# A change to a kernel

A Trainium2 kernel in Tile. Each change is traced through the code before it is run; then its result is given, and at the end why.

## The inputs

From the reference program:

~~~python
D_MODEL = 1024
BATCH = 1
SEQ = 2048
DEPTH = 1
GRID_W = 64
CTX_LEN = 256
N_MIXERS = 3
MIX_SHORTCONV = 0
MIX_HYENA = 1
MIX_ATTN = 2
CONV_W = 3
EPS = 1e-6
HY_ORDER = 2
HY_EMB = 33
HY_BANDS = (HY_EMB - 1) // 2
HY_FILTER_HIDDEN = 64
HY_FAST_DECAY = 0.3
HY_SLOW_DECAY = 1.5
HY_TARGET = 1e-2
HEAD_DIM = 128
N_Q_HEADS = D_MODEL // HEAD_DIM
N_KV_HEADS = 2
Q_PER_KV = N_Q_HEADS // N_KV_HEADS
AXIS_DIM = HEAD_DIM // 2
ROPE_THETA = 10000.0
Q_BLOCK = 128
N_EXPERTS = 16
EC_CAPACITY_FACTOR = 2
D_EXPERT = D_MODEL
kernel_name = "hybrid_conv_hyena_gqa_ec_moe_dit"
_drawn_inputs = setup_inputs
def setup_inputs(seed: int = 0) -> dict:
    key = jax.random.key(seed)
    ks = iter(jax.random.split(key, 40))
    D, F = D_MODEL, D_EXPERT
    nA, nB, nC = (len(_layers_of(k)) for k in range(N_MIXERS))
    QKV = (N_Q_HEADS + 2 * N_KV_HEADS) * HEAD_DIM
    def nrm(shape, s):
        return jax.random.normal(next(ks), shape, jnp.float32) * s
    return {
        "x": nrm((BATCH, SEQ, D), 1.0),
        "c": nrm((BATCH, D), 1.0),
        "ctx": nrm((BATCH, CTX_LEN, D), 1.0),
        "c_ctx": nrm((D,), 1.0),
        "ada_w": nrm((DEPTH, D, 6 * D), 0.5 * D ** -0.5),
        "ada_b": nrm((DEPTH, 6 * D), 0.01),
        "norm_g": 1.0 + nrm((DEPTH, 2, D), 0.02),
        "sc_w_in": nrm((nA, D, 3 * D), D ** -0.5),
        "sc_conv": nrm((nA, CONV_W, D), CONV_W ** -0.5),
        "sc_w_out": nrm((nA, D, D), D ** -0.5),
        "hy_w_in": nrm((nB, D, (HY_ORDER + 1) * D), D ** -0.5),
        "hy_conv": nrm((nB, CONV_W, (HY_ORDER + 1) * D), CONV_W ** -0.5),
        "hy_f_w1": nrm((nB, HY_EMB, HY_FILTER_HIDDEN), HY_EMB ** -0.5),
        "hy_f_b1": nrm((nB, HY_FILTER_HIDDEN), 0.02),
        "hy_f_w2": nrm((nB, HY_FILTER_HIDDEN, HY_FILTER_HIDDEN), HY_FILTER_HIDDEN ** -0.5),
        "hy_f_b2": nrm((nB, HY_FILTER_HIDDEN), 0.02),
        "hy_f_w3": nrm((nB, HY_FILTER_HIDDEN, 2 * HY_ORDER * D), HY_FILTER_HIDDEN ** -0.5),
        "hy_sin_freq": 1.0 + nrm((nB, HY_FILTER_HIDDEN), 0.02),
        "hy_skip": nrm((nB, HY_ORDER, D), 1.0),
        "hy_w_out": nrm((nB, D, D), D ** -0.5),
        "at_w_qkv": nrm((nC, D, QKV), D ** -0.5),
        "at_q_g": 1.0 + nrm((nC, HEAD_DIM), 0.02),
        "at_k_g": 1.0 + nrm((nC, HEAD_DIM), 0.02),
        "at_w_o": nrm((nC, N_Q_HEADS * HEAD_DIM, D), (N_Q_HEADS * HEAD_DIM) ** -0.5),
        "moe_router": nrm((DEPTH, D, N_EXPERTS), D ** -0.5),
        "moe_w_gate": nrm((DEPTH, N_EXPERTS, D, F), D ** -0.5),
        "moe_w_up": nrm((DEPTH, N_EXPERTS, D, F), D ** -0.5),
        "moe_w_down": nrm((DEPTH, N_EXPERTS, F, D), F ** -0.5),
    }
def setup_inputs(seed=0):
    import zlib
    import numpy as np
    out = dict(_drawn_inputs(seed))
    spreads = {}
    factors = {'ada_b': 3.664, 'norm_g': 4.03}
    for name, (base, spread) in spreads.items():
        noise = np.random.default_rng([zlib.crc32(name.encode()), seed]).standard_normal(out[name].shape)
        drawn = base * np.exp(spread * noise) if base else spread * noise
        out[name] = jnp.asarray(drawn.astype(out[name].dtype))
    for name, factor in factors.items():
        out[name] = (out[name] * factor).astype(out[name].dtype)
    return out
~~~

## The kernel

This version passes the check below. Parts that the changes do not touch are left out, as marked.

~~~python
from contextlib import ExitStack
import concourse.bass as bass
import concourse.tile as tile
from concourse import mybir
from concourse._compat import with_exitstack
F32 = mybir.dt.float32
F32R = mybir.dt.float32r
BF = mybir.dt.bfloat16
I32 = mybir.dt.int32
U16 = mybir.dt.uint16
AF = mybir.ActivationFunctionType
ALU = mybir.AluOpType
AX = mybir.AxisListType
PSUM = bass.MemoryType.PSUM
P = 128
D = 1024
L = 2048
E = 16
CAP = 256
KD = D // P
NB = L // P
NQ = 4
QT = L // NQ
EPS = 1e-6
LOW = 14
N_HI = 8
N_LO = 7
NF = 2
FEW = 21
LOW_FEW = 13
N_FEW = (4, 3)
N_DMA = NB - 3
N_FOUR = N_DMA // 4 * 4
N_GROUP = 7
AHEAD = 3, 4
PLAIN = 8
def dram(src, offset, ap):
    return bass.AP(tensor=src.tensor, offset=src.offset + offset, ap=ap)
@with_exitstack
def block_kernel(ctx: ExitStack, tc, x, c, ada_w, ada_b, norm_g, w_in, conv, w_out, router, wg, wu, wd, out):
    nc = tc.nc
    ctx.enter_context(tc.manual_schedule())
    consts = ctx.enter_context(tc.tile_pool(name="consts", bufs=1))
    wpool = ctx.enter_context(tc.tile_pool(name="weights", bufs=1))
    mm = ctx.enter_context(tc.tile_pool(name="mm", bufs=6, space=PSUM))
    tp = ctx.enter_context(tc.tile_pool(name="tp", bufs=2, space=PSUM))
    small = ctx.enter_context(tc.tile_pool(name="small", bufs=2))
    n_raw, n_split = 3, 8
    vscr = tc.dram_tile([P, KD, L], F32, name="vscr")
# ... lines 50 to 56 stand in the diff
    nc.vector.tensor_scalar(identf, jp, 0.0, None, op0=ALU.is_equal)
    ones_f = consts.tile([P, P], F32, name="ones_f")
    nc.vector.memset(ones_f, 1.0)
    spacer = consts.tile([1, 1], F32, name="spacer")
    mhalf = consts.tile([P, 1], F32, name="mhalf")
    nc.gpsimd.memset(mhalf, -0.5)
    def row_cols(name, parts, eng=nc.sync):
        t = consts.tile([P, P], F32, name=name)
        nc.gpsimd.memset(t, 0.0)
        r = 0
        for src, offset, n in parts:
            eng.dma_start(t[r:r + n], dram(src, offset, [[P, n], [1, P]]))
            r += n
        return t, r
    def to_cols(name, t, r):
        pt = tp.tile([P, P], F32, name="prow", tag="tp")
        nc.tensor.transpose(pt, t, identf)
        cols = consts.tile([P, r], F32, name=name)
        nc.vector.tensor_copy(cols, pt[:, 0:r])
        return cols
    c_col = to_cols("c_col", *row_cols("c_row", [(c, 0, 8)]))
    s_col = consts.tile([P, 8], F32, name="s_col")
    nc.scalar.activation(s_col, c_col, AF.Exp, scale=-1.0)
    nc.vector.tensor_scalar(s_col, s_col, 1.0, None, op0=ALU.add)
    nc.vector.reciprocal(s_col, s_col)
    nc.vector.tensor_mul(s_col, s_col, c_col)
    A1 = consts.tile([P, 8], F32, name="A1")
    sh1 = consts.tile([P, 8], F32, name="sh1")
    g2b = consts.tile([P, D], F32, name="g2b")
    affh = consts.tile([P, 2, E, 8], F32, name="aff")
    affq = consts.tile([P, 4, 2, NF, 8], F32, name="affq")
# ... lines 88 to 90 left out
    parts = identf.rearrange("p (b h e) -> p h b e", b=4, h=2)
# ... lines 92 to 94 left out
    def constants(scratch):
        before = consts.tile([P, P], BF, name="before")
        nc.vector.tensor_scalar(before, jp, 0.0, None, op0=ALU.is_gt)
# ... lines 98 to 125 left out
        mult = consts.tile([P, 5], F32, name="mult")
        nc.gpsimd.iota(mult, pattern=[[4, 5]], base=1, channel_multiplier=0, allow_small_or_imprecise_dtypes=True)
        yield
        nc.vector.tensor_scalar(mult, mult, repf, None, op0=ALU.add)
        stepq = consts.tile([P, N_FEW[0] + N_FEW[1], 3], F32, name="stepq")
        biasq = consts.tile([P, N_FEW[0] + N_FEW[1], 2], F32, name="biasq")
        for i in range(N_FEW[0] + N_FEW[1]):
# ... lines 133 to 138 left out
            nc.gpsimd.tensor_scalar(biasq[:, i], mult[:, 3:5], -st, 0.5 * unit, op0=ALU.mult, op1=ALU.add)
# ... lines 140 to 148 left out
        bias = consts.tile([P, N_HI + N_LO, 2], F32, name="bias")
        for i in range(N_HI + N_LO):
# ... lines 151 to 154 left out
            for j in range(2):
                nc.gpsimd.memset(bias[:, i, j:j + 1], 0.5 * (float(1 << LOW) if i < N_HI else 1.0) - (j + 2) * st)
# ... lines 157 to 172 left out
        return before, ones_b, tri, slot_r, step, bias, need, zero1, cnts, aux, same, quick
    pieces, n_load, n_high, n_done = [], 6, 6, 6
    ws_of = {}
    def add_piece(src, offset, ap, shape):
        pieces.append((src, offset, ap, shape))
# ... lines 178 to 182 left out
    def load_piece(i):
        src, offset, ap, shape = pieces[i]
# ... lines 185 to 190 left out
        load_by[0].dma_start(t, dram(src, offset, ap))
        raws[i] = t
    load_end = [6]
    def load_here(t):
        nonlocal n_load
        i = n_load
        src, offset, ap, shape = pieces[i]
        nc.sync.dma_start(t, dram(src, offset, ap))
        raws[i] = t
        extra.append(i)
# ... lines 201 to 214 left out
    def split_low(i, eng=None, part=0, n=1):
# ... lines 216 to 219 left out
        s = slice(part * w, (part + 1) * w)
        (eng or nc.vector).tensor_sub(t[:, 1, ..., s], raw[..., s], t[:, 0, ..., s].bitcast(F32))
        if part == n - 1:
            raws.pop(i)
# ... lines 224 to 227 left out
    def split_to(i, eng=None):
        while n_done <= min(i, len(pieces) - 1):
            split_low(n_done, eng)
# ... lines 231 to 234 left out
    for m, ct in [(0, 0)] * 6 + [x for u in units for x in u]:
        add_piece(w_in, m * D + ct * P, [[3 * D, P], [3 * D * P, KD], [1, P]], [KD, P])
    w_o = [add_piece(w_out, k * P * D, [[D, P], [1, D]], [D]) for k in range(KD)]
    w_moe = {}
    def add_moe(m, e, h):
        for kk in range(KD // 2):
            for mm_ in (m if isinstance(m, tuple) else (m,)):
                w_moe[mm_, e, h, kk] = add_piece((wg, wu, wd)[mm_], (e * D + 2 * kk * P) * D + h * QT,
                                                 [[D, P], [P * D, 2], [1, QT]], [2, QT])
# ... lines 244 to 249 left out
    def rstd_of(src, junk, eng=None):
        ss = small.tile([P, 2], F32, name="ss", tag="ss", bufs=4)
        if eng:
            eng.scalar_tensor_tensor(junk, src, 1.0, src, op0=ALU.mult, op1=ALU.mult, accum_out=ss[:, 0:1])
        else:
            nc.scalar.activation(junk, src, AF.Square, accum_out=ss[:, 0:1])
        nc.gpsimd.tensor_scalar(ss[:, 1:2], ss[:, 0:1], 1.0 / D, EPS, op0=ALU.mult, op1=ALU.add)
# ... lines 257 to 259 left out
    def keys_of(tile_, pS, low):
        n = pS.shape[1]
        part = tile_("part", I32, 2 * n).rearrange("p (h n) -> p h n", h=2)
        nc.vector.tensor_scalar(part[:, 0], pS.bitcast(I32), low, low, op0=ALU.logical_shift_right,
                                op1=ALU.logical_shift_left)
        nc.vector.tensor_scalar(part[:, 1], pS.bitcast(I32), (1 << low) - 1, None, op0=ALU.bitwise_and)
        keys = tile_("keys", F32, 2 * n).rearrange("p (h n) -> p h n", h=2)
        nc.vector.tensor_copy(keys, part)
# ... lines 268 to 276 left out
    def search_few(scratch, keys, work):
# ... lines 278 to 280 left out
        for part in range(2):
            key = keys[:, 0]
            if part:
                nc.vector.scalar_tensor_tensor(key, key, found[0], keys[:, 1], op0=ALU.add, op1=ALU.add)
            unit = 1.0 if part else float(1 << LOW_FEW)
            first_it = part * N_FEW[0]
            neg, nb = zero1, biasq[:, first_it]
            for i in range(N_FEW[part]):
                it, last = first_it + i, i == N_FEW[part] - 1
                st = unit * float(FEW) ** (N_FEW[part] - 1 - i)
                cnt = small_tile("cntq", 2, 5)
                for j in (3, 4, 0, 1, 2):
                    hit = scratch(j, n)
                    if j < 3:
                        nc.vector.scalar_tensor_tensor(hit, key, neg, stepq[:, it, j:j + 1].to_broadcast([P, n]),
                                                       op0=ALU.add, op1=ALU.is_ge, accum_out=cnt[:, j:j + 1])
                    else:
                        with nc.allow_low_precision(reason="integers up to 256"):
                            nc.scalar.activation(hit, key, AF.Sign, bias=nb[:, j - 3:j - 2],
# ... lines 300 to 304 left out
                pc = tp.tile([P, 20], F32, name="pc", tag="tp")
                nc.tensor.matmul(pc, sameq, each.rearrange("p o j -> p (o j)"), start=True, stop=True)
                if not last:
                    nbase = small_tile("nbase", n=2)
                    nc.vector.tensor_scalar(nbase, biasq[:, it + 1], neg, None, op0=ALU.add)
# ... lines 310 to 312 left out
                if not last:
                    nb = small_tile("nb", n=2)
                    nc.vector.scalar_tensor_tensor(nb, hd[:, 20:21].to_broadcast([P, 2]), -st, nbase, op0=ALU.mult,
                                                   op1=ALU.add)
                nn = small_tile("neg", 4)
                nc.vector.tensor_scalar(nn, hd[:, 20:21], -st, neg, op0=ALU.mult, op1=ALU.add)
                neg = nn
            found.append(neg)
        return bits_of(*found)
    def spread(thr, pick_):
        pT = tp.tile([P, P], F32, name="pT", tag="tp")
        nc.tensor.transpose(pT, thr.to_broadcast([P, P]), identf)
# ... lines 325 to 327 left out
    with tc.tile_pool(name="mix", bufs=1) as mix, ExitStack() as ctx_mixd:
        def b4(name, shape=[P, D]):
            return mix.tile(shape, F32, name=name, tag="b4", bufs=4)
        def hl_tile(shape, dt=F32R, name="hl"):
            return mix.tile(shape, dt, name=name, tag="hl", bufs=19)
# ... lines 333 to 340 left out
        def junk_tile():
            return m2("junk", D, BF)
# ... lines 343 to 346 left out
        B11, T1, T2, B21, T3, B22, T4, B12 = range(N_GROUP + 1)
        def load_x(q, b0=0, b1=4):
            xq.setdefault(q, [])
            pair_ = None
            for b in range(b0, b1):
                if q == 1:
                    pair_ = big_tile([P, 2, D], F32, "xt") if b % 2 == 0 else pair_
                    t = pair_[:, b % 2]
                else:
                    t = b4("xt")
                nc.sync.dma_start(t, x[0, q * QT + b * P:q * QT + (b + 1) * P, :])
                xq[q].append(t)
        def norm_x(q, b, eng=None, r=None):
            t = xq[q][b]
            r = r or rstd_of(t, junk_tile())
            if eng is nc.scalar:
# ... lines 363 to 366 left out
        def turn_x(q, k):
            pt = pt_hl[q, k] = tp.tile([P, QT], F32, name="pt", tag="tp")
            for b in range(4):
                nc.tensor.transpose(pt[:, b * P:(b + 1) * P], xq[q][b][:, k * P:(k + 1) * P], identf)
        def scale_x(q, k):
            pt, full = pt_hl.pop((q, k)), m2("full")
            t = hl[q, k] = hl_tile([P, 2, QT])
            nc.scalar.activation(t[:, 0], pt, AF.Identity, scale=A1[:, k:k + 1], bias=sh1[:, k:k + 1])
            nc.scalar.activation(full, pt, AF.Identity, scale=A1[:, k:k + 1], bias=sh1[:, k:k + 1])
# ... lines 376 to 379 left out
        def to_hl(q, k):
            turn_x(q, k)
            pt, j = pt_hl.pop((q, k)), k % 4
            if k < 4:
                fulls[j] = b4("fb", [P, 2, QT])
            full = fulls[j][:, k // 4]
            t = hl[q, k] = hl_tile([P, 2, QT])
            nc.scalar.activation(t[:, 0], pt, AF.Identity, scale=A1[:, k:k + 1], bias=sh1[:, k:k + 1])
            nc.scalar.activation(full, pt, AF.Identity, scale=A1[:, k:k + 1], bias=sh1[:, k:k + 1])
# ... lines 389 to 393 left out
        def load_ada_cols(g):
            k0, n = groups[g]
            ada_t[g] = []
            for r in range(0, KD, 2):
                t = hl_tile([P, 2, 2, n * P], F32)
                ada_t[g].append(t)
                for j in range(2):
                    nc.sync.dma_start(t[:, j], dram(ada_w, (r + j) * P * 6 * D + k0 * P,
                                                    [[6 * D, P], [D, 2], [1, n * P]]))
        def ada_row(g, r):
            return ada_t[g][r // 2][:, r % 2].rearrange("p h c -> p (h c)")
        def ada_cols(g, r0, r1):
            for r in range(r0, r1):
# ... lines 407 to 412 left out
                else:
                    nc.vector.scalar_tensor_tensor(ada_a[g], ada_row(g, r), s_col[:, r:r + 1], ada_a[g],
                                                   op0=ALU.mult, op1=ALU.add)
            if r1 == KD:
                ada_t.pop(g)
        pcols = {}
        def ada_mm(g, v, col):
            n, new = groups[g][1], g not in pcols
            if new:
                pcols[g] = tp.tile([P, 2, n], F32, name="pcol", tag="tp")
# ... lines 423 to 427 left out
        def ada_sum(g):
            ada_mm(g, ada_a.pop(g), ones_f[:, 0:1])
        def ada_fix(g, j):
            k = groups[g][0] + j
            s = slice(k, k + 1)
            nc.scalar.activation(sh1[:, s], pcols[g][:, 0, j:j + 1], AF.Identity, bias=bsh_col[:, s])
            nc.scalar.activation(A1[:, s], pcols[g][:, 1, j:j + 1], AF.Identity, bias=A0[:, s], scale=g0_col[:, s])
            if j == groups[g][1] - 1:
                pcols.pop(g)
        def in_mm(ps, q, W, k):
            t = hl[q, k]
            for m in range(3):
                wh, wl = W(k, m)
                nc.tensor.matmul(ps[m], wh, t[:, 0], start=(k == 0), stop=False)
                nc.tensor.matmul(ps[m], wl, t[:, 0], start=False, stop=False)
            for m in range(3):
                nc.tensor.matmul(ps[m], W(k, m)[0], t[:, 1], start=False, stop=(k == KD - 1))
        def in_out(ps, q, ct):
            pb, pc, pv = ps
            last = q == NQ - 1
            n = QT + 1 if last else QT
            cs = m2("cs")
            nc.scalar.activation(cs, pc, AF.Copy)
            u = m2("u", QT + 3)
            nc.gpsimd.tensor_copy(u[:, 0:2], carry[:, ct, 0:2])
            nc.vector.tensor_mul(u[:, 2:2 + QT], cs, pv)
            if last:
                nc.gpsimd.memset(u[:, QT + 2:QT + 3], 0.0)
            y = m2("y", QT + 1)
            nc.scalar.activation(y[:, 0:n], u[:, 1:1 + n], AF.Copy, scale=cw[1][:, ct:ct + 1])
            nc.vector.scalar_tensor_tensor(y[:, 0:n], u[:, 0:n], cw[0][:, ct:ct + 1], y[:, 0:n],
                                           op0=ALU.mult, op1=ALU.add)
            nc.vector.scalar_tensor_tensor(y[:, 0:n], u[:, 2:2 + n], cw[2][:, ct:ct + 1], y[:, 0:n],
                                           op0=ALU.mult, op1=ALU.add)
            nc.vector.tensor_mul(y[:, 1:n], y[:, 1:n], pb[:, 0:n - 1])
            t0 = q * QT
            if q:
                nc.gpsimd.tensor_mul(y[:, 0:1], y[:, 0:1], carry[:, ct, 2:3])
                nc.gpsimd.dma_start(vscr[:, ct, t0 - 1:t0 - 1 + n], y[:, 0:n])
            else:
                nc.gpsimd.dma_start(vscr[:, ct, 0:n - 1], y[:, 1:n])
# ... lines 469 to 503 stand in the diff
        def W_chan(ct):
            return lambda k, m: tuple(w_pair[m, k // 4][:, j, k % 4, ct * P:(ct + 1) * P] for j in range(2))
        def load_w(g):
            for m in range(3):
                if g == 0:
                    w_raw[m, 0] = wpool.tile([P, 4, 2 * P], F32, name="raw", tag="raw", bufs=n_raw)
                elif g == 2:
                    w_raw[m, 1] = hl_tile([P, 4, 2 * P], F32)
                nc.sync.dma_start(w_raw[m, g // 2][:, 2 * (g % 2):2 * (g % 2) + 2],
                                  dram(w_in, 2 * g * P * 3 * D + m * D, [[3 * D, P], [3 * D * P, 2], [1, 2 * P]]))
        def part_w(g, m):
            return w_pair[m, g // 2], w_raw[m, g // 2], slice(2 * (g % 2), 2 * (g % 2) + 2)
        def high_w(g, ms=range(3)):
            for m in ms:
                if g % 2 == 0:
                    w_pair[m, g // 2] = wpool.tile([P, 2, 4, 2 * P], F32R, name="ws", tag="ws", bufs=n_split)
                t, raw, s = part_w(g, m)
                nc.scalar.activation(t[:, 0, s], raw[:, s], AF.Copy)
        def low_w(g, m):
            t, raw, s = part_w(g, m)
            nc.vector.tensor_sub(t[:, 1, s], raw[:, s], t[:, 0, s].bitcast(F32))
        def wake(n):
            t = mm.tile([P, QT], F32, name="pm", tag="mm")
            for i in range(n):
                nc.tensor.transpose(t[:, 0:P], xq[0][0][:, 0:P], identf)
        def keep(k, full):
            nc.gpsimd.dma_start(fscr[0][(B11, B21)[k // 4], k % 4], full)
        def mm_pair(i, k):
            in_mm(pair[i], 0, W_chan(i), k)
        load_x(0)
# ... lines 534 to 537 left out
        vrow, nr = row_cols("v_row", [(ada_b, 0, 16), (norm_g, 0, 8), (conv, 0, 24)], nc.gpsimd)
        rs = [rstd_of(xq[0][b], junk_tile(), nc.vector if b % 2 else None) for b in range(3)]
        norm_x(0, 0, nc.scalar, rs[0])
        rs.append(rstd_of(xq[0][3], junk_tile(), nc.vector))
# ... lines 542 to 548 left out
        nc.vector.scalar_tensor_tensor(A0, bsc_col, 1.0, g0_col, op0=ALU.add, op1=ALU.mult)
# ... lines 550 to 577 left out
            mm_pair(0, k)
            turn_x(0, k + 1)
            full = scale_x(0, k + 1)
            if more_g:
                ada_cols(g + 1, 1, 5)
            low_x(0, k + 1, full)
            keep(k + 1, full)
            mm_pair(1, k)
            if more_g:
                turn_x(0, k + 2)
                high_w(g + 1)
                ada_cols(g + 1, 5, KD)
            else:
                for b in range(4):
                    norm_x(1, b, None if b % 2 else nc.scalar, rs[b])
            mm_pair(0, k + 1)
            if g < 2:
                load_ada_cols(g + 2)
                load_w(g + 2)
            if g == 1:
                load_x(1)
            if more_g:
                ada_sum(g + 1)
                low_w(g + 1, 0)
            else:
                in_out(pair[0], 0, 0)
                to_hl(1, 0)
            mm_pair(1, k + 1)
        to_hl(1, 1)
        to_hl(1, 2)
        load_end[0] = len(pieces)
# ... lines 609 to 621 stand in the diff
            if t + 1 < KD:
                ada_load(g, t + 1, eng)
        rows_F = {}
        def full_x(q, k, dst):
            pt = pt_hl.pop((q, k))
            nc.scalar.activation(dst, pt, AF.Identity, scale=A1[:, k:k + 1], bias=sh1[:, k:k + 1])
        def save_full(j):
            t = hl_tile([P, 2, QT], F32, "fx")
            for h in range(2):
                turn_x(2, j + 4 * h)
                full_x(2, j + 4 * h, t[:, h])
            for h in range(2):
                nc.gpsimd.dma_start(fscr[1][(B11, B21)[h], j], t[:, h])
        def load_other(ps_, j):
            rows_F[j] = hl_tile([P, 2, QT], F32, "fy")
            for h in range(2):
                nc.sync.dma_start(rows_F[j][:, h], fscr[ps_][(B11, B21)[h], j])
        grp, full_of, big_of = [{}, {}], {}, {}
        def home(ps_, g, j):
            if g in (T1, T2, T3, T4, B12):
                if j % 2 == 0:
                    big_of[ps_, g] = big_tile([P, 2, 2, QT], name="tg")
                t = big_of[ps_, g][:, j % 2]
            else:
                t = hl_tile([P, 2, QT], name="tg")
            grp[ps_][g, j] = t
            return t
        def first_sums(j):
            f, lo = fulls.pop(j), rows_F.pop(j)
            t = tsum[j] = wide("tsum", [P, 2, QT])
# ... lines 652 to 658 left out
        def first_split(j):
            t, t1 = tsum.pop(j), home(0, T1, j)
# ... lines 661 to 664 left out
        def rstd_to(q, b):
            rstds[q, b] = rstd_of(xq[q][b], hl_tile([P, D], BF, "junk"))
        def save_other(j):
            hi = hi_of[j] = hl_tile([P, 2, QT], F32, "fx")
# ... lines 669 to 671 left out
        def save_sums(j):
            lo = lo_of[j] = rows_F.pop(j)
# ... lines 674 to 682 left out
        def save_last(j):
            hi, lo = hi_of.pop(j), lo_of.pop(j)
# ... lines 685 to 688 left out
        def load_full(s):
            if s < len(halves):
                ps_, g, i = halves[s]
                full_of[s] = b4("fu", [P, 2, QT])
                nc.sync.dma_start(full_of[s], fscr[ps_][g, 2 * i:2 * i + 2].rearrange("j p t -> p j t"))
        def split_full(s):
            ps_, g, i = halves[s]
            f = full_of.pop(s)
# ... lines 697 to 711 left out
        def piece_done(i):
            nonlocal n_high, n_done
            raws.pop(i)
# ... lines 715 to 717 left out
        jobs = [(u, i) for u in range(len(units)) for i in range(4 if u == PLAIN else N_GROUP)]
# ... lines 719 to 725 left out
        def make_block(u, i):
            a, b = first_s + 2 * u, first_s + 2 * u + 1
            t = blk[u, i] = hl_tile([P, 2, KD // 2, P], name="sb")
# ... lines 729 to 741 left out
            elif i == 1:
                nc.vector.tensor_sub(raw_half(b, 0), raw_half(b, 0), raw_half(a, 0))
            elif i == 3:
                nc.vector.tensor_sub(raw_half(a, 0), raw_half(b, 1), raw_half(b, 0))
            elif i == 4:
                nc.vector.tensor_sub(raw_half(b, 0), raw_half(a, 1), raw_half(b, 0))
                piece_done(a)
            elif i == 6:
# ... lines 750 to 757 left out
        def at(n, f):
            later.setdefault(n, []).append(f)
# ... lines 760 to 768 left out
        def conv_rest(ps_, ct, c, v):
            n = 2 * QT + ps_
            nc.vector.scalar_tensor_tensor(c[:, 0:n], v[:, 0:n], cw[0][:, ct:ct + 1], c[:, 0:n],
                                           op0=ALU.mult, op1=ALU.add)
            nc.vector.scalar_tensor_tensor(c[:, 0:n], v[:, 2:2 + n], cw[2][:, ct:ct + 1], c[:, 0:n],
                                           op0=ALU.mult, op1=ALU.add)
            if not ps_:
                nc.vector.tensor_copy(carry[:, ct, 0:2], v[:, n:n + 2])
        def conv_gate(ps_, ct, gate):
            n = 2 * QT + ps_
            c = convs.pop(ct)
# ... lines 780 to 786 left out
        def behind_unit(u, n, x, y):
            (m, ct), (_, ct2) = units[u]
            ps_ = int(u > PLAIN)
            if m == 0:
                at(n + 1, lambda: conv_gate(ps_, ct, x))
                at(n + 2, lambda: conv_gate(ps_, ct2, y))
            else:
                convs[ct] = x
                at(n + 1, lambda: conv_start(ps_, ct, x, y))
                at(n + 2, lambda: conv_tap(ps_, ct, x, y))
                at(n + 3, lambda: conv_rest(ps_, ct, x, y))
        q0, q1 = slice(2, 2 + QT), slice(2 + QT, 2 + 2 * QT)
        def unit_step(u, i, st, n):
# ... lines 800 to 803 left out
            product(o, blk.pop((u, i)), [gs[i, j] for j in range(KD // 2)], i in (0, 1, 3), True)
# ... lines 805 to 807 left out
            if i in (0, 1, 2, 4, 6):
                dst = {0: (x, q0), 1: (y, q1), 2: (x, q1), 4: (y, q0), 6: (y, q0)}[i]
                nc.scalar.activation(dst[0][:, dst[1]], o, AF.Copy)
            if i in (3, 4, 5):
                at(n + 1, lambda: nc.vector.tensor_add(*((x[:, q0], x[:, q0], o), (y[:, q1], y[:, q1], y[:, q0]),
                                                         (x[:, q1], x[:, q1], o))[i - 3]))
            elif i == 6:
                behind_unit(u, n, x, y)
        def plain_step(u, i, st, n):
# ... lines 817 to 822 left out
            if i > 3:
                blk.pop((u, i % 4))
            if i % 2:
                dst = st["xy"[i // 2 % 2]]
                nc.scalar.activation(dst[:, q1 if i > 3 else q0], st["o"], AF.Copy)
# ... lines 828 to 853 left out
                        first_split(3)
                        load_full(1)
                        load_full(2)
                        load_full(3)
                else:
                    if k in (4, 5, 7):
                        refill((4, 5, 7).index(k))
                    if k in (4, 6, 7):
                        make_to((4, 6, 7).index(k))
            pend = (ps, 1, ct)
        for k in range(4):
            grp[0][B22, k] = hl[1, k + 4]
        n0, n1 = N_GROUP * PLAIN, N_GROUP * PLAIN + 8
        prog = [(u, i) for u in range(len(units)) for i in range(8 if u == PLAIN else N_GROUP)]
        n_steps = len(prog)
        at(0, lambda: in_out(*pend))
        for n in range(3):
            at(n + 1, lambda s=3 + n: split_full(s))
        for n in range(4):
            at(4, lambda b=n: load_x(2, b, b + 1))
            at(6 + n, lambda b=n: rstd_to(2, b))
            at(8 + n, lambda b=n: norm_x(2, b, None, rstds.pop((2, b))))
            at(13 + n, lambda j=n: save_full(j))
            at(16, lambda b=n: load_x(3, b, b + 1))
            at(18 + n, lambda b=n: rstd_to(3, b))
            at(20 + n, lambda b=n: norm_x(3, b, None, rstds.pop((3, b))))
            at(22 + 4 * n, lambda j=n: load_other(1, j))
            at(24 + 4 * n, lambda j=n: save_other(j))
            at(25 + 4 * n, lambda j=n: save_sums(j))
            at(27 + 4 * n, lambda j=n: save_last(j))
# ... lines 884 to 894 stand in the diff
        def some_constants():
            if not made:
                try:
                    next(consts_of)
                except StopIteration as e:
                    made.append(e.value)
        for n in range(4, 44):
            at(n, some_constants)
        def router_in():
            nc.sync.dma_start(rt, dram(router, 0, [[E, P], [E * P, KD], [1, E]]))
        def router_split():
            nc.scalar.activation(rts[:, :, 0], rt, AF.Copy)
            nc.vector.tensor_sub(rts[:, :, 1], rt, rts[:, :, 0].bitcast(F32))
            for t in made[0][8]:
                nc.vector.tensor_copy(t, made[0][7].to_broadcast([P, 4]))
        at(44, router_in)
        at(48, router_split)
        bc = {}
        def out_load(tb):
            vb_of[tb] = hl_tile([P, KD, P], F32)
            nc.sync.dma_start(vb_of[tb], vscr[:, :, tb * P:(tb + 1) * P])
        def out_split(tb):
            vb = vb_of.pop(tb)
            vh = hl_tile([P, KD, P])
            vl = hl_tile([P, KD, P])
            nc.scalar.activation(vh, vb, AF.Copy)
            nc.vector.tensor_sub(vl, vb, vh.bitcast(F32))
            vs_of[tb] = vh, vl
        vb_of, vs_of = {}, {}
        W_LOADS, W_SPLITS = (3, 2), {3: 0, 1: 2, 0: 3}
        for n, (u, i) in enumerate(prog):
            if i == 0:
                st = {}
            if n < n0:
                make_to(min(n + AHEAD[0], n0 + 3))
            elif n < n1:
                make_to(max(n0 + 3, n - 1))
            else:
                make_to(n - 4 + AHEAD[1])
            for f in later.pop(n, []):
                f()
# ... lines 936 to 943 stand in the diff
            if left in W_LOADS:
                load_here(hl_tile([P, D], F32, "wr"))
            if left in W_SPLITS:
                split_to(w_o[W_SPLITS[left]])
            if left == 1:
                out_split(0)
                out_load(1)
        before, ones_b, tri, slot_r, step, bias, need, zero1, cnts, aux, same, quick = made[0]
        g1b, A2b, sh2b = bc[2], bc[4], bc[3]
        split_to(w_o[5])
        for n in sorted(later):
            for f in later[n]:
                f()
        chan.close()
        mixd = ctx_mixd.enter_context(tc.tile_pool(name="mixd", bufs=1, reuse_waits="tile"))
        def m2(name, n=QT, dt=F32):
            return mixd.tile([P, n], dt, name=name, tag="m2", bufs=5)
        n_xt = [0]
        def b4(name, shape=[P, D]):
            n_xt[0] += name == "xt"
            if name == "xt" and n_xt[0] % 3:
                return mixd.tile(shape, F32, name=name, tag="xt", bufs=2)
            return hl_tile(shape, F32, name)
        junk = mixd.tile([P, D], BF, name="junk")
        xt_of, u_of, ps_of, pl_of, hT_, ex_of, ss_of, r_of, pt_of = ({} for _ in range(9))
        def half(h):
            return slice(h * QT, (h + 1) * QT)
        def out_load_x(tb):
            xt_of[tb] = b4("xt")
            nc.sync.dma_start(xt_of[tb], x[0, tb * P:(tb + 1) * P, :])
# ... lines 974 to 984 left out
        def out_res(tb, h, soon=None):
            if h == 0:
                u_of[tb] = b4("u")
                ss_of[tb] = small.tile([P, 4], F32, name="ss", tag="ss", bufs=4)
            xt, u, ss, s = xt_of[tb], u_of[tb], ss_of[tb], half(h)
            if soon:
# ... lines 991 to 994 left out
                nc.vector.tensor_mul(gA, ps_of[tb][h], g1b[:, s])
# ... lines 996 to 998 left out
            nc.vector.tensor_mul(u[:, s], ps_of[tb][h], g1b[:, s])
            nc.vector.tensor_add(xt[:, s], u[:, s], xt[:, s])
            nc.scalar.activation(junk[:, s], xt[:, s], AF.Square, accum_out=ss[:, h:h + 1])
            nc.vector.tensor_mul(u[:, s], xt[:, s], A2b[:, s])
        def out_rms(tb):
            ss = ss_of.pop(tb)
            nc.gpsimd.tensor_add(ss[:, 2:3], ss[:, 0:1], ss[:, 1:2])
            nc.gpsimd.tensor_scalar(ss[:, 3:4], ss[:, 2:3], 1.0 / D, EPS, op0=ALU.mult, op1=ALU.add)
# ... lines 1007 to 1013 left out
        def halves_out(tb, u, hs=slice(0, 2)):
            if hs.start == 0:
                uh_of[tb] = hl_tile([P, 2, D], U16)
            uh = uh_of[tb]
            nc.scalar.activation(uh[:, hs], u.bitcast(U16).rearrange("p (d h) -> p h d", h=2)[:, hs], AF.Copy)
            if hs.stop == 2:
                nc.sync.dma_start(hhalf[tb * P:(tb + 1) * P], uh)
                if tb < N_DMA:
                    tr_of[tb] = hl_tile([P, 2 * KD, P], U16)
                    nc.sync.dma_start_transpose(tr_of[tb], uh.rearrange("p h d -> p (h d)"))
        tr_of = {}
        def router_join(tb):
            tr = tr_of.pop(tb).rearrange("p (h k) t -> p h (k t)", h=2)
            full = hl_tile([P, KD, P], F32)
# ... lines 1028 to 1030 left out
            hi, lo = hT_[tb] = hl_tile([P, KD, P]), hl_tile([P, KD, P])
# ... lines 1032 to 1037 left out
        def out_h2(tb):
            xt, u = xt_of.pop(tb), u_of.pop(tb)
            for s in (half(0), half(1)):
                nc.vector.scalar_tensor_tensor(u[:, s], u[:, s], r_of[tb][0], sh2b[:, s], op0=ALU.mult, op1=ALU.add)
# ... lines 1042 to 1044 left out
        def router_t_high(tb, g):
            u = u_of[tb]
            if g == 0:
                hT_[tb] = hl_tile([P, KD, P]), hl_tile([P, KD, P])
            pt = pt_of[tb, g] = tp.tile([P, 4, P], F32, name="pt", tag="tp")
            for j in range(4):
                nc.tensor.transpose(pt[:, j], u[:, (4 * g + j) * P:(4 * g + j + 1) * P], identf)
            nc.scalar.activation(hT_[tb][0][:, 4 * g:4 * g + 4], pt, AF.Copy)
        def router_t_low(tb, g):
            s = slice(4 * g, 4 * g + 4)
            nc.vector.tensor_sub(hT_[tb][1][:, s], pt_of.pop((tb, g)), hT_[tb][0][:, s].bitcast(F32))
# ... lines 1056 to 1058 left out
        def router_mm(tb, k0=0, k1=KD):
            if k0 == 0:
                pl_of[tb] = tp.tile([2 * E, P], F32, name="plt", tag="tp")
            pt = pl_of[tb]
            hh, hl_ = hT_[tb]
            for k in range(k0, k1):
                w = rts[:, k].rearrange("p j e -> p (j e)")
                nc.tensor.matmul(pt, w, hh[:, k], start=(k == 0), stop=False)
                nc.tensor.matmul(pt, w, hl_[:, k], start=False, stop=(k == KD - 1))
            if k1 == KD:
# ... lines 1069 to 1072 left out
                nc.scalar.activation(pl_of[tb], pt, AF.Copy)
        lt_of = []
        def router_four(b0):
            pl = tp.tile([P, 4, E], F32, name="pl", tag="tp")
# ... lines 1077 to 1082 left out
            nc.vector.tensor_reduce(sm[:, 0:4], pl, axis=AX.X, op=ALU.max)
            nc.vector.tensor_sub(lg, pl, each(sm[:, 0:4]))
            nc.scalar.activation(ex, lg, AF.Exp)
            nc.vector.tensor_reduce(sm[:, 4:8], ex, axis=AX.X, op=ALU.add)
# ... lines 1087 to 1096 left out
        def router_sum(tb):
            pl = tp.tile([P, E], F32, name="pl", tag="tp")
            nc.tensor.matmul(pl, pl_of[tb], fold[0:2 * E, 0], start=True, stop=True)
            pl_of[tb] = pl
        def router_sm(tb):
            pl = pl_of.pop(tb)
            sm = small.tile([P, 3], F32, name="sm", tag="sm", bufs=4)
            lg = small.tile([P, E], F32, name="lg", tag="lg", bufs=2)
            r = r_of.pop(tb)[1]
# ... lines 1106 to 1109 left out
            nc.vector.tensor_reduce(sm[:, 0:1], lg, axis=AX.X, op=ALU.min)
            ex = small.tile([P, E], F32, name="ex", tag="ex", bufs=4)
            nc.scalar.activation(ex, lg, AF.Exp, bias=sm[:, 0:1], scale=-1.0, accum_out=sm[:, 1:2])
# ... lines 1113 to 1118 left out
        def router_gate(tb):
            a, ex = affh[:, tb // 8, :, tb % 8], ex_of.pop(tb)
# ... lines 1121 to 1125 left out
        def shift_logits():
            st = b4("st")
            for g in range(2):
                pt = tp.tile([P, 4, P], F32, name="pt", tag="tp")
                for j in range(4):
                    nc.tensor.transpose(pt[:, j], sh2b[:, (4 * g + j) * P:(4 * g + j + 1) * P], identf)
                nc.scalar.activation(st[:, half(g)], pt.rearrange("p j t -> p (j t)"), AF.Copy)
            pl = tp.tile([P, E], F32, name="pl", tag="tp")
# ... lines 1134 to 1170 left out
        for tb in range(NB - 1):
# ... lines 1172 to 1174 left out
            for k in range(KD):
# ... lines 1176 to 1179 left out
                elif k == 3:
                    shift_logits()
                elif k == 5:
# ... lines 1183 to 1188 left out
        for k in range(KD):
# ... lines 1190 to 1195 left out
            if k == 4:
                gA, xA = m2("gA"), m2("xA")
                nc.vector.tensor_mul(gA, g1b[:, half(1)], A2b[:, half(1)])
                nc.vector.tensor_mul(xA, xt_of[tb][:, half(1)], A2b[:, half(1)])
# ... lines 1200 to 1209 left out
        pS = tp.tile([P, P], F32, name="pS", tag="tp")
        nc.tensor.transpose(pS, affq.rearrange("p j h e c -> p (j h e c)"), identf)
        first = w_moe[0, 0, 0, 0]
        def spare(it):
            if it < 4:
                s = slice(it * CAP, (it + 1) * CAP)
                nc.vector.scalar_tensor_tensor(u[:, s], u[:, s], r, sh2b[:, s], op0=ALU.mult, op1=ALU.add)
# ... lines 1217 to 1227 left out
    def search(key, base, unit, n):
        neg, nb = zero1, bias[:, base]
        for i in range(n):
            st = unit * 4.0 ** (n - 1 - i)
            cnt = cnts[i % 2]
            for j in range(3):
                hit = route.tile([P, CAP], BF, name="hit", tag="hit", bufs=3)
                if j == 0:
                    nc.vector.scalar_tensor_tensor(hit, key, neg, step[:, base + i:base + i + 1].to_broadcast([P, CAP]),
                                                   op0=ALU.add, op1=ALU.is_ge, accum_out=cnt[:, 0:1])
                else:
                    with nc.allow_low_precision(reason="integers up to 256"):
                        nc.scalar.activation(hit, key, AF.Sign, bias=nb[:, j - 1:j], accum_out=cnt[:, j:j + 1])
            if i + 1 < n:
                nbase = small_tile("nbase2", n=2)
                nc.vector.tensor_scalar(nbase, bias[:, base + i + 1], neg, None, op0=ALU.add)
            yield
            pc = tp.tile([P, 4], F32, name="pc", tag="tp")
# ... lines 1246 to 1250 left out
            nc.vector.tensor_scalar(nn, hd[:, 3:4], -st, neg, op0=ALU.mult, op1=ALU.add)
            if i + 1 < n:
                nb = small_tile("nb2", n=2)
                nc.vector.scalar_tensor_tensor(nb, hd[:, 3:4].to_broadcast([P, 2]), -st, nbase, op0=ALU.mult,
                                               op1=ALU.add)
# ... lines 1256 to 1258 left out
    def slots(e0, n, T, name):
# ... lines 1260 to 1268 left out
        rows = min(4, n) * 2 * NB
        cols = [ge[:, 4 * g:4 * g + min(4, n)].rearrange("p e m b -> p (e m b)") for g in range(max(1, n // 4))]
        pcount = tp.tile([rows, len(cols)], F32, name="pcount", tag="tp")
        for g, t in enumerate(cols):
            nc.tensor.matmul(pcount[:, g:g + 1], t, ones_b, start=(g == 0), stop=True, skip_group_check=True)
        count = route.tile([rows, len(cols)], BF, name="count" + name, bufs=1)
# ... lines 1275 to 1277 left out
        prefix = tp.tile([P, n, 2, NB], F32, name="prefix", tag="tp")
        for g, t in enumerate(cols):
            o = prefix[:, 4 * g:4 * g + min(4, n)].rearrange("p e m b -> p (e m b)")
            nc.tensor.matmul(o, before, t, start=(g == 0), stop=False, skip_group_check=True)
            nc.tensor.matmul(o, count[:, g:g + 1].to_broadcast([rows, P]), tri[0:rows, 0:rows], start=False, stop=True,
# ... lines 1283 to 1285 left out
        nc.vector.scalar_tensor_tensor(slot, slot, float(2 * L), place[:, :, 0], op0=ALU.mult, op1=ALU.add)
# ... lines 1287 to 1292 left out
        nc.vector.scalar_tensor_tensor(row, mask[:, :, :, 1], float(-P), slot, op0=ALU.mult, op1=ALU.add)
# ... lines 1294 to 1298 left out
    def search_all():
        pS = tp.tile([P, 2, P], F32, name="pS", tag="tp")
        for h in range(2):
            nc.tensor.transpose(pS[:, h], affh[:, h].rearrange("p e c -> p (e c)"), identf)
        keys = keys_of(lambda name, dt, n: route.tile([P, n], dt, name=name, bufs=1), pS.rearrange("p h t -> p (h t)"), LOW)
        t_hi = yield from search(keys[:, 0], 0, float(1 << LOW), N_HI)
        nc.vector.scalar_tensor_tensor(keys[:, 0], keys[:, 0], t_hi, keys[:, 1], op0=ALU.add, op1=ALU.add)
# ... lines 1306 to 1310 left out
    moe = ctx.enter_context(tc.tile_pool(name="moe", bufs=1, reuse_waits="tile"))
# ... lines 1312 to 1324 left out
    def pick(e):
        oh, ax = oh_of.pop(e)
        pi = tp.tile([P, 2, 5], F32, name="pi", tag="tp")
# ... lines 1328 to 1332 left out
        nc.vector.scalar_tensor_tensor(idx, pk[:, :, 1], float(P), pk[:, :, 0], op0=ALU.mult, op1=ALU.add)
        xs_of[e] = []
        for s in range(2):
            if e:
                xs, src = moe.tile([P, 2 * D], U16, name="xs", tag="xs", bufs=2), hhalf.rearrange("t h d -> t (h d)")
            else:
                xs, src = moe.tile([P, D], F32, name="xs", tag="xs", bufs=2), hscr
            nc.gpsimd.indirect_dma_start(
                out=xs, out_offset=None, in_=src,
                in_offset=bass.IndirectOffsetOnAxis(ap=idx[:, s:s + 1], axis=0))
            xs_of[e].append(xs)
# ... lines 1344 to 1347 left out
    def fetch(e, i, bank=None):
# ... lines 1349 to 1352 left out
        pt = (bank or tp).tile([P, 4, P], F32, name="pt", tag="mm" if bank else "tp")
        for j in range(4):
            nc.tensor.transpose(pt[:, j], xs[:, (4 * g + j) * P:(4 * g + j + 1) * P], identf)
        d = (slice(None), slice(4 * g, 4 * g + 4), slice(s * P, (s + 1) * P))
        nc.scalar.activation(xT[:, 0][d], pt, AF.Copy)
        nc.vector.tensor_sub(xT[:, 1][d], pt, xT[:, 0][d].bitcast(F32))
# ... lines 1359 to 1364 left out
    def join(e, s):
        tr = tr_of.pop((e, s)).rearrange("p (h k) t -> p h (k t)", h=2)
# ... lines 1367 to 1409 left out
    def index_parts(parts):
        ixs = small_tile("tbits", n=3, dt=I32)
        for i, (s, c0, n) in enumerate(parts):
            ix = ix_of[s, c0] = ixs[:, i:i + 1]
            nc.vector.tensor_scalar(ix, idx_of[E - 1][:, s:s + 1], float(D // n), float(c0 // n), op0=ALU.mult,
                                    op1=ALU.add)
    def scatter_part(s, c0, n):
# ... lines 1417 to 1419 left out
        st = nc.gpsimd.indirect_dma_start(
            out=out.rearrange("b t (c d) -> (b t c) d", d=n), out_offset=bass.IndirectOffsetOnAxis(ap=ix, axis=0),
            in_=ot_of[E - 1][s][:, c0:c0 + n], in_offset=None, compute_op=ALU.add)
        for b in parts_of_last:
            tc.declare_no_dep(st.ins, b.ins, reason="an expert's rows are distinct")
        parts_of_last.append(st)
    def last_down(ps, product):
        ots = ot_of[E - 1]
        def finish(s, o, c0, n):
            nc.vector.scalar_tensor_tensor(ots[s][:, c0:c0 + n], o, gate_of[E - 1][:, s:s + 1], g2b[:, c0:c0 + n],
# ... lines 1430 to 1444 left out
    def down(e, dh, between=lambda kk: None):
# ... lines 1446 to 1462 left out
        if dh == 0:
            ot_of[e] = [moe.tile([P, D], F32, name="ot", tag="ot", bufs=3) for _ in range(2)]
        ots = ot_of[e]
        c0 = slice(dh * H, (dh + 1) * H)
        for s in range(2):
            nc.vector.scalar_tensor_tensor(ots[s][:, c0], ps[s], gate_of[e][:, s:s + 1], g2b[:, c0],
# ... lines 1469 to 1474 left out
        if dh == 1:
            for s in range(2):
                if s:
                    nc.gpsimd.memset(spacer, 0.0)
                st = nc.gpsimd.indirect_dma_start(
                    out=out_rows, out_offset=bass.IndirectOffsetOnAxis(ap=idx_of[e][:, s:s + 1], axis=0),
                    in_=ots[s], in_offset=None, compute_op=ALU.add)
                if s == 0:
                    scat[e] = st
                else:
                    tc.declare_no_dep(st.ins, scat[e].ins, reason="an expert's rows are distinct")
# ... lines 1486 to 1493 left out
    warm = tp.tile([P, QT], F32, name="warm", tag="tp")
# ... lines 1495 to 1531 left out
_INS = ["x", "c", "ada_w", "ada_b", "norm_g", "sc_w_in", "sc_conv", "sc_w_out", "moe_router",
        "moe_w_gate", "moe_w_up", "moe_w_down"]
def kernel(**inputs):
# ... lines 1535 to 1539 left out
    for name in _INS:
        a = np.ascontiguousarray(inputs[name])
        arrays[f"in_{name}_dram"] = a
        args.append(nc.dram_tensor(f"in_{name}_dram", a.shape, mybir.dt.from_np(a.dtype), kind="ExternalInput").ap())
    args.append(nc.dram_tensor("out_0_dram", (1, L, D), F32, kind="ExternalOutput").ap())
# ... lines 1545 to 1548 left out
~~~

## The check

Each version is built for the chip and then run in the instruction-level simulator with its race detector on. The run must end, and the outputs must be finite and agree with the reference within bounds. A version can fail by a data race, a semaphore race, a deadlock, NaN or inf, wrong values, a read of memory that it has not written, or a refusal by the build. The simulator fills memory that was never written with NaN and refuses most reads of bytes that still belong to an earlier tile. Tile gives a tile its slot at its first write; tiles of one tag take their slots in the order in which the code first writes them, while other ready work may be reordered; a deadlock over slots is found when the kernel is built. The race detector takes semaphore waits and drains, with what follows from them, as order. Queue order serves between TensorE's matmuls and transposes, except in the row-tile case below; on another engine it does not order a compute instruction's write after an earlier compute instruction's read, whatever the distance. It also counts as data races, when nothing orders them, two engines on one PSUM bank and 32-partition quadrant, reads included; two matmuls from different row tiles of one tiling mode into one bank and quadrant; and two Pool instructions in which different Q7 cores both read or both write the same 16 partitions, the cores being counted from each operand's start partition. A wait on an engine's compute instruction covers its earlier compute instructions. Most reads of SBUF or PSUM bytes last written under another tensor's name are refused, padding included.

## Change 1, to the kernel above

~~~diff
--- before.py
+++ after.py
@@ -50,7 +50,7 @@
     hscr = tc.dram_tile([L, D], F32, name="hscr")
     hhalf = tc.dram_tile([L, 2, D], U16, name="hhalf")
     fscr = [tc.dram_tile([N_GROUP + 1, KD // 2, P, QT], F32, name=f"fscr{i}") for i in range(2)]
-    rows = tc.dram_tile([3, D], F32, name="rows")
+    rows = tc.dram_tile([4, D], F32, name="rows")
     jp = consts.tile([P, P], I32, name="jp")
     nc.gpsimd.iota(jp, pattern=[[1, P]], base=0, channel_multiplier=-1)
     identf = consts.tile([P, P], F32, name="identf")
@@ -469,35 +469,45 @@
             if not last:
                 nc.gpsimd.tensor_copy(carry[:, ct, 0:2], u[:, QT:QT + 2])
                 nc.vector.tensor_copy(carry[:, ct, 2:3], pb[:, QT - 1:QT])
-        def bcast_load(dst, src, off, eng=nc.sync):
-            eng.dma_start(dst, dram(src, off, [[0, P], [1, D]]))
-        ada_acc, ada_in, ada_dst, ada_g = {}, {}, {}, []
+        ada_acc, ada_in = {}, {}
+        BL = 32
         def ada_load(g, k, eng=nc.sync):
             ada_in[g, k] = b4("aw")
             eng.dma_start(ada_in[g, k], ada_w[0, k * P:(k + 1) * P, g * D:(g + 1) * D])
-        def ada_add(g, k, dst=None):
+        def ada_add(g, k):
             t = ada_in.pop((g, k))
-            if dst is None:
-                if k == 0:
-                    ada_dst[g] = g2b if g == 5 else b4("dst")
-                dst = ada_dst[g]
             if k == 0:
                 ada_acc[g] = b4("acc")
-            if k == 0:
                 nc.vector.tensor_scalar(ada_acc[g], t, s_col[:, 0:1], None, op0=ALU.mult)
             else:
                 nc.vector.scalar_tensor_tensor(ada_acc[g], t, s_col[:, k:k + 1], ada_acc[g], op0=ALU.mult, op1=ALU.add)
-            if k == 0:
-                bcast_load(dst, ada_b, g * D)
-        def ada_end(g, dst):
-            for h in range(2):
-                pt = tp.tile([P, QT], F32, name="pt", tag="tp")
-                nc.tensor.matmul(pt, ones_f, ada_acc[g][:, h * QT:(h + 1) * QT], start=True, stop=True)
-                nc.vector.tensor_add(dst[:, h * QT:(h + 1) * QT], pt, dst[:, h * QT:(h + 1) * QT])
-            if g == 4:
-                nc.vector.scalar_tensor_tensor(dst, dst, 1.0, ada_g.pop(), op0=ALU.add, op1=ALU.mult)
-            if g < 5:
-                nc.gpsimd.dma_start(rows[g - 2:g - 1], dst[0:1])
+        def ada_end(g, i):
+            if i == 0:
+                ada_acc[g, "w"] = hl_tile([P, 5 * BL], F32, "aw")
+            part, fold4, res, bias, gain = (ada_acc[g, "w"][:, BL * j:BL * (j + 1)] for j in range(5))
+            def blocks(t, offset):
+                return dram(t, offset, [[1, BL], [BL, BL]])
+            if i == 0:
+                t = ada_acc[g, "t"] = b4("dst")
+                nc.vector.transpose(t, ada_acc.pop(g))
+                nc.gpsimd.tensor_add(fold4, identf[:, 0:BL], identf[:, BL:2 * BL])
+                for j in (2, 3):
+                    nc.gpsimd.tensor_add(fold4, fold4, identf[:, BL * j:BL * (j + 1)])
+            elif i == 1:
+                t = ada_acc.pop((g, "t"))
+                nc.vector.tensor_reduce(part, t.rearrange("p (b c) -> p b c", c=BL), axis=AX.X, op=ALU.add)
+                nc.sync.dma_start(bias[0:BL], blocks(ada_b, g * D))
+                if g == 4:
+                    nc.sync.dma_start(gain[0:BL], blocks(norm_g, D))
+            elif i == 2:
+                pt = tp.tile([BL, BL], F32, name="pt", tag="tp")
+                nc.tensor.matmul(pt, fold4, part, start=True, stop=True)
+                nc.vector.tensor_add(res[0:BL], pt, bias[0:BL])
+                if g == 4:
+                    nc.vector.scalar_tensor_tensor(res[0:BL], res[0:BL], 1.0, gain[0:BL], op0=ALU.add, op1=ALU.mult)
+            else:
+                nc.sync.dma_start(bass.AP(tensor=rows.tensor, offset=rows.offset + (g - 2) * D, ap=[[1, BL], [BL, BL]]),
+                                  res[0:BL])
         def new_banks():
             return [mm.tile([P, QT], F32, name="pm", tag="mm") for _ in range(3)]
         w_pair, w_raw = {}, {}
@@ -609,13 +619,10 @@
         load_to(n_done + n_raw - 1)
         pend = (pair[1], 0, 1)
         def ada_step(g, t):
-            if t == KD + 1:
-                ada_end(g, ada_dst[g])
+            if t > KD:
+                ada_end(g, t - KD - 1)
             if 0 < t <= KD:
                 ada_add(g, t - 1)
-            if (g, t) == (4, KD):
-                ada_g.append(b4("gt"))
-                bcast_load(ada_g[0], norm_g, D, nc.gpsimd)
             eng = nc.gpsimd
             if t == 0:
                 ada_load(g, 0, eng)
@@ -884,11 +891,11 @@
             at(47, lambda s=n: load_full(6 + s))
         for s, n in enumerate((51, 52, 53, 54, 55, 56, 57, 58, 59, 60, 61, 62, 64, 65, 66, 67)):
             at(n, lambda s=s: refill(6 + s))
-        ada_at = [n1 + N_GROUP * v + i for v in range(N_GROUP + 4) for i in ((1, 2, 3, 5) if v and v % 3 == 0 else (1, 3, 5))]
+        ada_at = [n1 + N_GROUP * v + i for v in range(N_GROUP + 5) for i in ((1, 2, 3, 5) if v and v % 3 == 0 else (1, 3, 5))]
         ada_at = [n for n in ada_at if n > n1 + 2]
-        for t in range(4 * KD + 2):
+        for t in range(4 * KD + 5):
             for i, g in enumerate((5, 3, 2, 4)):
-                if 0 <= t - KD * i < KD + 2:
+                if 0 <= t - KD * i < KD + 5:
                     at(ada_at[t], lambda g=g, t=t - KD * i: ada_step(g, t))
         made = []
         consts_of = constants(lambda name, n: hl_tile([P, n], F32, name))
@@ -936,8 +943,8 @@
             (plain_step if u == PLAIN else unit_step)(u, i, st, n)
             left = n_steps - 1 - n
             if left == 5:
-                for g, name in ((2, "g1b"), (4, "A2b"), (3, "sh2b")):
-                    bc[g] = b4(name)
+                for g, name in ((2, "g1b"), (4, "A2b"), (3, "sh2b"), (5, "")):
+                    bc[g] = b4(name) if name else g2b
                     nc.gpsimd.dma_start(bc[g], bass.AP(tensor=rows.tensor, offset=rows.offset + (g - 2) * D, ap=[[0, P], [1, D]]))
             if left == 4:
                 out_load(0)
~~~

### Trace

1. The hunks, in order.
- `rows` grows from `[3, D]` to `[4, D]`: one more DRAM row, for g = 5.
- `bcast_load`, `ada_dst` and `ada_g` go; `ada_add` no longer makes a bias tile.
- `ada_end(g, i)` becomes four stages. They use one `hl` tile `[P, 160]`, one `b4` tile "dst", a `tp` bank `[32, 32]`, DMAs from `ada_b` and `norm_g`, and a store to a row of `rows`.
- `ada_step` calls `ada_end` for t = 9..12, and the "gt" tile goes.
- `ada_at` covers one more v; the loop runs `4 * KD + 5` = 37 trips.
- At `left == 5`, a fourth broadcast load fills `g2b` from `rows`.

2. Is the block arithmetic right? The Trainium skill's page on VectorE says that its transpose works on independent 32×32 blocks. So t[32q+i, 32b+j] = acc[32q+j, 32b+i]. The reduce over c gives part[32q+i, b] = sum over j of acc[32q+j, 32b+i]. `fold4` sums four column blocks of the identity, so fold4[p, m] = 1 where p mod 32 = m. The matmul gives pt[m, b] = the column total at 32b+m. `blocks` reads element m + 32b, and the store writes with the same `[[1, BL], [BL, BL]]`. Bias, gain and result agree; the values are right.

3. Are the operands legal? `pt` is `[32, 32]` fp32, 128 bytes in one bank. K = 128 and M = 32, with both operands starting at partition 0. `tensor_add(res[0:BL], pt, bias[0:BL])` has one PSUM input. The Pool adds touch SBUF only, all from partition 0, so each Q7 core stays on its own partitions. Row indices are g − 2 = 0..3 in four rows. Nothing is out of bounds.

4. Are all read bytes of the `hl` tile written? `fold4` and `part` are written on 128 partitions and read on 128. `bias` and `gain` are written on partitions 0..31 and read there; `gain` only for g = 4, where it was loaded in stage 1. `res` is written in stage 2 and read in stage 3. No byte of this tile is read early.

5. Do the `b4` slots suffice (four)? At t = 9 of one group the next is at t' = 1. Live at that point: acc(g), two "aw" tiles and the new "dst", which is four. The transpose is then the last reader of acc(g), and the next acc follows it. The add releases an "aw" before the next load's tile. "dst" is released by the reduce one step later. Four are enough at the overlap.

6. Does `hl` have room for the extra tile? It has 19 slots, and one tile of 640 bytes per partition is held over four steps. Some `hl` users are in lines left out (`make_to`, parts of `make_block`), so the total is not formed here. This remains an unproven risk.

7. When do the stages run? n0 = 7·8 = 56, n1 = 64. `ada_at` keeps n > 66: v = 0 gives 67, 69 (indices 0–1). v = 1 gives 72, 74, 76 (2–4); v = 2 gives indices 5–7. v = 3 gives 86, 87, 88, 90 (8–11); v = 4, 5 give 12–17. v = 6 gives 18–21; v = 7, 8 give 22–27; v = 9 gives 28–31. v = 10 gives 135, 137, 139 (32–34). v = 11 gives 142, 144, 146 (35–37). There are 38 entries, so 37 trips index legally.

8. The last group is g = 4, i = 3, starting at t = 24. Its t − 24 = 9, 10, 11, 12 are trips 33, 34, 35, 36. So its stages run at n = 137 (transpose), 139 (reduce and loads), 142 (matmul and gain) and 144 (store to `rows` row 2). The earlier groups end 8 trips earlier each: g = 2 stores at trip 28, n = 128; g = 3 at trip 20; g = 5 at trip 12.

9. When does the reader run? The broadcast stands under `if left == 5`, with `left = n_steps - 1 - n`. `n_steps` depends on `units`, whose list is left out, but `behind_unit` fixes its shape. A unit with m = 0 serves two channels, and any other unit serves one channel (x and y of one ct). So two channels cost three units. The first pass handles ct 2..7, since ct 0 and 1 go by `mm_pair` and `in_mm`: 9 units, u = 0..8, which agrees with `PLAIN = 8` and `ps_ = int(u > PLAIN)`. The second pass has 8 channels: 12 units. n_steps = 8·7 + 8 + 12·7 = 148. The new v range, 0..11, also matches twelve units.

10. So `left == 5` at n = 142. In that trip the callbacks from `later.pop(n, [])` run first, among them stage 2 of g = 4, and then the loads are written. Does the load of `bc[4]` from row 2 come after its store? The store `nc.sync.dma_start(... offset=rows.offset + (g - 2) * D ...)` for g = 4 is traced at n = 144, two trips later. In the old code the last trip was 33, at n = 137, before 142; there the order held.

11. Can Tile mend this? It tracks dependencies in traced order, so the load at 142 depends only on earlier writes. The store at 144 becomes a write after a read, ordered behind the load. Rows 0, 1 and 3 are stored before n = 142, so `g1b`, `sh2b` and `g2b` are sound. Row 2 has no other writer. `A2b = bc[4]` therefore takes 4 KiB of DRAM that nothing has written.

12. The consequence: `A2b` feeds `tensor_mul(u[:, s], xt[:, s], A2b[:, s])`, so the unwritten fill, which is NaN, would travel into the router and the experts. The first event is the read itself.

13. Weighing: the arithmetic, operands, row indices and `b4` slots close. The `hl` room is only a possibility. The early read of row 2 happens on every schedule, given the derived 148 steps. The expected failure is a read of DRAM never written, with NaN as its nearest alternative label.

Verdict before the run: it reads memory that it has not written, or goes out of bounds (chance of passing: 6 in 100).

### Result

The version produced NaN or inf.

~~~text
NonfiniteError: rows_79 has 131072 nan elements, 100%
~~~

## Trying a fix

Steps 8 to 11 found this fault. The 131072 elements of `rows_79` are one broadcast of P × D = 128 × 1024, and 100% NaN fits row 2 loaded into `bc[4]` at n = 142. The store must be traced by trip 35, whose callbacks precede that load.

~~~diff
--- before.py
+++ after.py
@@ -622,4 +622,6 @@
             if t > KD:
                 ada_end(g, t - KD - 1)
+            if t == KD + 3:
+                ada_end(g, 3)
             if 0 < t <= KD:
                 ada_add(g, t - 1)
@@ -894,7 +896,7 @@
         ada_at = [n1 + N_GROUP * v + i for v in range(N_GROUP + 5) for i in ((1, 2, 3, 5) if v and v % 3 == 0 else (1, 3, 5))]
         ada_at = [n for n in ada_at if n > n1 + 2]
-        for t in range(4 * KD + 5):
+        for t in range(4 * KD + 4):
             for i, g in enumerate((5, 3, 2, 4)):
-                if 0 <= t - KD * i < KD + 5:
+                if 0 <= t - KD * i < KD + 4:
                     at(ada_at[t], lambda g=g, t=t - KD * i: ada_step(g, t))
         made = []
~~~

Stages 2 and 3 now share one trip. For g = 4 that is trip 35, `ada_at[35]` = 142, and its callbacks run before the broadcasts, so the load of row 2 depends on its store. The `hl` tile is released earlier and no `b4` tile is added. What remains is the derived count of 148 steps, which leaves no spare trip, and later faults or value differences that the NaN hid, since the run had not passed this load. Chance of passing: 85 in 100.

The patched version passed the check.

The run confirms that the store of row 2, now traced in trip 35, precedes the load; the patched version was not run on a chip. The patch cures the fault and keeps all four stages, but gives up the separate trip between stages 2 and 3 for every group. "The store must be traced by trip 35" holds only while the load stays put: the code also allows writing it later, untried. The 148 steps rest on the left-out `units`.

## Why change 1 failed

The deciding rule is Tile's: dependencies follow the written order, so a store written after a load of the same bytes becomes a write after that read and never its producer. Before the change the last trip's callbacks, at n = 137, wrote the store ahead of the loads under `left == 5`.

A chip would be harmed too: the written order makes the load take row 2 before its store, whatever that DRAM holds, so `A2b` would be wrong. That was not run on a chip.

The trace in hindsight. The forecast of a failure and its mechanism were right; its label was not, since the run reported NaN, which step 13 held only as the nearest alternative. Steps 8 to 11 decided it, and they hold. Step 9 rested on the left-out `units`, inferred from `behind_unit` and `PLAIN`; the two results bound the load to n = 142 or 143, in line with it: with the store written at 144 it came too late, with the store among the callbacks of 142 it came in time. Step 6 left `hl` room open. A deadlock over slots is found when the kernel is built, and change 1 got past the build to a value error, so its slots did not deadlock. The patched version keeps that tile for one trip less, and its pass shows that the room suffices there. The spread of NaN in step 12 was not seen in a run.

To carry over. When a change moves a store to a later step, as by splitting the last stage of a scheduled job, compute where each group's store is now written and compare it with the place where its reader is written. Tile takes dependencies from the written sequence and will not move a store ahead of an earlier-written load of the same bytes.
